# A change to a kernel

A Trainium2 kernel in raw Bass. Each change is traced through the code before it is run; then its result is given, and at the end why.

## The inputs

From the reference program:

~~~python
D_MODEL = 1024
BATCH = 1
SEQ = 256
DEPTH = 1
MLA_HEADS = 8
MLA_NOPE = 64
MLA_ROPE = 32
MLA_QK = MLA_NOPE + MLA_ROPE
MLA_V = 64
MLA_W = MLA_HEADS * MLA_V
MLA_Q_RANK = 256
MLA_KV_RANK = 128
ROPE_THETA = 10000.0
Q_BLOCK = 128
RWKV_HEADS = 8
RWKV_N = 64
RWKV_W = RWKV_HEADS * RWKV_N
DECAY_LORA = 64
AAA_LORA = 64
GATE_LORA = 128
MIX_W = MLA_W + RWKV_W
MLA_IN = MLA_Q_RANK + MLA_KV_RANK + MLA_ROPE
RWKV_IN = 3 * RWKV_W + DECAY_LORA + AAA_LORA + GATE_LORA
IN_W = MLA_IN + RWKV_IN
N_GROUPS = 4
EXPERTS_PER_GROUP = 8
N_EXPERTS = N_GROUPS * EXPERTS_PER_GROUP
TOP_K = 2
D_EXPERT = 256
NORM_EPS = 1e-6
LNX_EPS = 64e-5
DEPTH_2 = 2
D_PLE = 256
D_POOL = 512
D_CONV = D_MODEL - D_POOL
POOL_WINDOWS = (2, 4, 8, 16)
N_POOL_GROUPS = len(POOL_WINDOWS)
POOL_GROUP_DIM = D_POOL // N_POOL_GROUPS
CONV_WIDTH = 31
D_IN_PROJ = D_POOL + 2 * D_CONV
D_FF_DENSE = 2816
N_EXPERTS_2 = 8
D_FF_EXPERT = 3584
N_DENSE = (DEPTH_2 + 1) // 2
N_MOE = DEPTH_2 // 2
LN_EPS = 1e-5
def setup_inputs(seed=0):
    out = dict(first_inputs(seed))
    for name, value in second_inputs(seed + 1).items():
        if name != "x":
            out[name + "_2"] = value
    return out
def setup_inputs(seed=0):
    import zlib
    import numpy as np
    out = dict(_drawn_inputs(seed))
    spreads = {}
    factors = {'g_cq': 39.512,
     'rw_k_k': 44.671,
     'rw_k_a': 3.895,
     'rw_lnx_g': 7.944,
     'rw_lnx_b': 34.814,
     'b_group': 39.959,
     'b_expert': 22.173,
     'pool_scale_2': 5.848,
     'conv_b_2': 6.229,
     'conv_ln_g_2': 21.887,
     'conv_ln_b_2': 24.998,
     'g_kn': 16.512,
     'g_ckv': 3.293,
     'g_qn': 3.153,
     'g_mla_out': 6.902,
     'g_ffn': 4.526}
    for name, (base, spread) in spreads.items():
        noise = np.random.default_rng([zlib.crc32(name.encode()), seed]).standard_normal(out[name].shape)
        drawn = base * np.exp(spread * noise) if base else spread * noise
        out[name] = __import__('jax').numpy.asarray(drawn.astype(out[name].dtype))
    for name, factor in factors.items():
        out[name] = (out[name] * factor).astype(out[name].dtype)
    return out
~~~

## The kernel

This version passes the check below. Parts that the changes do not touch are left out, as marked.

~~~python
from contextlib import ExitStack
import numpy as np
import concourse.bass as bass
from concourse import mybir
F32 = mybir.dt.float32
I32 = mybir.dt.int32
U32 = mybir.dt.uint32
ALU = mybir.AluOpType
ACT = mybir.ActivationFunctionType
AX_X = mybir.AxisListType.X
RMAX = bass.bass_isa.ReduceOp.max
P = 128
D = 1024
S = 256
TT = S // P
KD = D // P
# ... lines 17 to 34 left out
NG, EG, E1, F1 = 4, 8, 32, 256
# ... lines 36 to 38 left out
IN2 = D_POOL + 2 * D_CONV
NPC = D_POOL // P
WINDOWS = (2, 4, 8, 16)
D_PLE = 256
FD = 2816
E2, F2 = 8, 3584
CAP2 = 128
SMALL = CAP2 // 2
ALPHA = float((2.0 * L2) ** 0.25)
LN_EPS = 1e-5
ROWS = {}
_at = 0
for _name, _n in (("mu", NF), ("w0", J), ("a0", J), ("k_k", J), ("k_a", J), ("r_k", J), ("g_cq", 2), ("g_ckv", 1),
                  ("g_mla", J), ("g_ffn", KD), ("pool_scale", L2 * NPC), ("conv_b", L2 * NPC), ("ln_g", L2 * NPC), ("ln_b", L2 * NPC)):
    ROWS[_name] = _at
    _at += _n
NROWS = _at
PLACE = 4096
# ... lines 57 to 63 stand in the diff
RUN_C = RUN_F // P
RUN_PLACES = 18
RING_RUNS = 16
SPARE_RUN = RUN_PLACES
EARLY_RUN = RUN_PLACES + 2
class Steps:
    def __init__(self, sem, names):
        self.sem = sem
        self.value = {name: n + 1 for n, name in enumerate(names)}
        self.raised = 0
    def raise_by(self, instruction, name):
        self.raised += 1
        assert self.value[name] == self.raised, (name, self.raised)
        instruction.then_inc(self.sem, 1)
    def __call__(self, name):
        return self.sem, self.value[name]
def dense_pe_steps():
    names = []
    for m in range(6):
        for at, i in enumerate((1, 2, 3, 7, 6, 4, 5)):
# ... lines 84 to 99 left out
def dense_dve_steps():
    names = ["T1 0", "T3 0", "S4 x", "S3 x"]
    for m in range(6):
        g = m // 2 - 1
        turned = m in (2, 4)
        names += [f"hT {g} 1"] if turned else []
        names += [f"C11 {m}"] + ([f"hT {g} 2"] if turned else []) + [f"T2 {m}", f"T4 {m}"] + ([f"hT {g} 3"] if turned else [])
        names += (["S w2 0"] if m == 5 else []) + [f"u2 {m}", f"u3 {m}", f"C21 {m}", f"u4 {m}", f"C12 {m}", f"C22 {m}"]
        names += [f"hT {m // 2} 0"] if m in (1, 3) else []
        names += [f"T1 {m + 1}", f"T3 {m + 1}"] if m < 5 else []
    names += ["U1 0", "U2 0", "U3 0", "hT 2 0", "U4 0", "hT 2 1", "hT 2 2", "S w2 1", "hT 2 3"]
# ... lines 111 to 113 left out
STEPS = {
    "consts": [
        "ident", "ones", "all",
    ],
    "pe_front": [
        "x turned", "rs spread", "c 0", "c 1", "feat 0", "feat 1", "cols", "feat 2", "c turned", "qkv 0",
        "feat 3", "qkv 1", "feat 6", "feat 4", "qkT 0", "qkT 1", "qkT 2", "qkT 3", "kk sums", "feat 5a", "qkT 4", "qkT 5", "qkT 6",
        "qkT 7", "kk spread", "low rank w", "scores 1", "low rank a", "scores 0", "feat 5", "pT 1", "pT 0", "den turned", "pv", "den spread",
# ... lines 122 to 139 left out
    "dve_front": [
        "x var", "rs diag", *(f"xT {k}" for k in range(8)), "cols", "c var", "c normed", "cT", "mixed r", "qk var 0",
        "qk read 0", "qk 0", "kk", "qk var 1", "qk read 1", "qk 1", "kk var", "mixed low", "kk rec", "kk normed", "cum", "max 1",
        "max 0", "less own", "pT1", "den rec", "mixed v", "tilde", "mla", "mla mixed", "masked 0 0", "masked 0 1", "masked 1 0",
        "masked 1 1", "low 0 0", "low 0 1", "mla var",
        "inv 0 0", "invT 0 0", "low 1 0", "inv 0 1", "invT 0 1", "low 1 1", "bonus rows", "low 2 0", "low 2 1", "inv 1 0", "invT 1 0",
        "inv 1 1", "invT 1 1", "low 3 0", "low 3 1", "inv 2 0", "invT 2 0", "inv 2 1", "invT 2 1", "low 4 0", "low 4 1", "bonus",
        "inv 3 0", "invT 3 0", "inv 3 1", "invT 3 1", "low 5 0", "low 5 1", "inv 4 0", "invT 4 0", "inv 4 1",
# ... lines 148 to 191 left out
def build(nc, x, positions, g_mix, w_in, g_cq, w_uq, g_ckv, w_uk, w_uv, g_qn, g_kn, g_mla_out, rw_mu, rw_w0, rw_w2,
# ... lines 193 to 196 left out
    with ExitStack() as ctx:
# ... lines 198 to 203 left out
        ring = sb("ring", [P, PLACES * PLACE])
        x_sb = sb("x_sb", [P, TT, D])
        xn = sb("xn", [P, TT, D])
        xT = sb("xT", [P, KD, S])
        work = sb("work", [P, 14368])
        c_sb = sb("c_sb", [P, TT, C_W])
        ident = sb("ident", [P, P])
        ones = sb("ones", [P, P])
        before = sb("before", [P, P])
# ... lines 213 to 224 left out
        ps = ctx.enter_context(nc.psum_tensor("ps", [P, 8, 512], F32))
        def cut(base, at, *shape):
            n = int(np.prod(shape))
            v = base[:, at:at + n]
            names = "abcde"[:len(shape)]
            if len(shape) == 1:
                return v
            return v.rearrange(f"p ({' '.join(names)}) -> p {' '.join(names)}", **dict(zip(names[1:], shape[1:])))
# ... lines 233 to 235 left out
        FC = 10 * HALFP
# ... lines 237 to 253 left out
        w_o_a = cut(ring, 0, 4, D)
        w_o_b = cut(ring, 6 * PLACE, 4, D)
# ... lines 256 to 287 left out
        low = cut(xn[:, 0, :], 0, TT, 2 * J, N)
# ... lines 289 to 306 left out
        ang, turn, trig = tiny(2, HALF), tiny(2, 2, HALF), tiny(2, 2, HALF)
        mx, den = tiny(2, H), tiny(2, H)
        ss_mla, sd_mla, rd_mla = tiny(2), tiny(2), tiny(2)
        bonus, d_end = tiny(2, H), tiny(J, NCH)
        mean, var = tiny(16), tiny(16)
        ld_x, ld_rows, ld_front, ld_gain = sem("ld_x"), sem("ld_rows"), sem("ld_front"), sem("ld_gain")
        ld_win = [sem(f"ld_win_{k}") for k in range(KD)]
        ld_uq, ld_woa, ld_wob = sem("ld_uq"), sem("ld_woa"), sem("ld_wob")
        out_written, gate_ready = sem("out_written"), sem("gate_ready")
        pool_step, act_step, dve_step = sem("pool_step"), sem("act_step"), sem("dve_step")
        consts = steps("consts")
        pe_f, act_f, dve_f = steps("pe_front"), steps("act_front"), steps("dve_front")
        ga_sel = cut(work, 0, TT, P)
        sc_sel = cut(work, 256, TT, P)
        sc_T = cut(work, 512, TT, P)
        xg = cut(work, 768, KD, P)
        hs = cut(work, 1792, 2, 512)
# ... lines 324 to 329 stand in the diff
        x_y_flat, x_flat = cut(work, 6912, 2 * D), x_sb[:, :, :].rearrange("p t n -> p (t n)")
        at_rt = [0]
        tables = c_sb[:, :, :].rearrange("p t n -> p (t n)")[:, 2 * P:]
        def rt(*shape):
            at = at_rt[0]
            at_rt[0] += int(np.prod(shape))
            return cut(tables, at, *shape)
        both_log, gtop, etop = rt(2, 8 + E1), rt(2, 8), rt(2, 8)
        glog, elog = both_log[:, :, 0:8], both_log[:, :, 8:8 + E1]
        gtop_i, etop_i = rt(2, 8), rt(2, 8)
        gsel, esel = rt(2), rt(2, 2)
        g_one, e_one = rt(2, NG), rt(2, 2, 8)
        in_group, spread_g = rt(2, 8), rt(2, NG, 8)
        diffs, w2 = rt(2, 5), rt(2, 2)
        gp = rt(2)
        comb8, mask8 = rt(2, 8), rt(2, 8)
        comb, mask, slot = rt(2, E1), rt(2, E1), rt(2, E1)
# ... lines 347 to 373 left out
        lnp = cut(work, 10040, 4, D)
# ... lines 375 to 380 left out
        pT_last = cut(xT[:, :, :].rearrange("p k s -> p (k s)"), D + D // 2, 2, S)
        gate_s = cut(work, 0, TT, D)
# ... lines 383 to 401 left out
        piece1 = [sem(f"piece1_{i}") for i in range(HALVES)]
        ahead1 = [sem(f"ahead1_{i}") for i in range(AHEAD)]
        used1 = sem("used1")
        q_sel, q_gath, q_xg, q_scT, q_silu, q_hid, q_hT, q_hTs, q_yg, q_scat, q_add, q_turn = (
            sem("q_" + n) for n in ("sel", "gathered", "xg", "scT", "silu", "hidden", "hT", "hTs", "yg", "scattered", "added",
# ... lines 407 to 411 left out
        e_sel, e_gath, e_xg, e_scT, e_turn, e_silu, e_hid, e_hT, e_hTs, e_yg, e_scat, e_add = (
            sem("e_" + n) for n in ("sel", "gathered", "xg", "scT", "turned", "silu", "hidden", "hT", "hTs", "yg", "scattered", "added"))
        run_rows, run_silu, run_hid, run_hTd, run_hTs, run_sel_w, run_sel, run_gath, run_xg, run_scT, run_y, run_scat, run_add = (
            sem("run_" + n) for n in ("rows", "silu", "hidden", "hT", "hTs", "sel_w", "sel", "gathered", "xg", "scT", "y",
# ... lines 416 to 419 left out
        last_cut = [sem(f"last_cut_{n}") for n in range(2)]
        more_done1, more_done2, more_added1 = sem("more_done1"), sem("more_done2"), sem("more_added1")
        q_y_left, q_yg_left, q_scat_left, q_add_left = (
            sem("q_" + n + "_left") for n in ("y", "yg", "scattered", "added"))
        q_sel_w, q_shift, e_sel_w, e_shift = sem("q_sel_w"), sem("q_shift"), sem("e_sel_w"), sem("e_shift")
        ld_gate_w, ld_ple_w = sem("ld_gate_w"), sem("ld_ple_w")
        ld_shift = [sem(f"ld_shift_{jj}") for jj in range(2)]
        EARLY = 2
        def feat_bank(i):
            return (4, 6, 2, 4, 5, 2, 7)[i]
        def turned_bank(n):
            return (0, 2, 6, 4)[n]
        def gram_bank(t, m):
            return (2, 0, 6, 4)[2 * t + m]
        NQ = E1 // 4
        UNITS = F2 // 512
        UD = [512] * 4 + [384] * 2
# ... lines 437 to 451 stand in the diff
                return ahead1[i], 16
            if i < AHEAD and not (isinstance(it, int) and it == 0):
                return piece1[i], it * 16
            return piece1[i], (it + 1) * 16
        def place(n):
            at = (n + 1) % PLACES * PLACE
            return ring[:, at:at + PLACE]
        def chunked(v, width):
            return v[:, 0:KD * width].rearrange("p (k n) -> p k n", k=KD)
        def columns_of(bank, f):
            return ps[:, bank:bank + (f + 511) // 512, :].rearrange("p b n -> p (b n)")[:, 0:f]
        def by_chunk(v):
            return v.rearrange("p (k q) -> p k q", k=KD)
        def eighths(v):
            return v.rearrange("p (q k) -> p k q", k=KD)
        def ffn_order(units):
            order = []
# ... lines 469 to 574 left out
        def ple_chunk(i):
            return run_place(PLACE_OF[PLE_PIECES[i]])[:, 0:D]
# ... lines 577 to 616 left out
        def down_blocks(j):
            v = place(dense_at("w2", j))[:, 0:DOWN[j] * D].rearrange("p (i a n) -> p i a n", a=2, n=D)
            return v[:, :, 0, 0:512], v[:, :, 0, 512:D], v[:, :, 1, 0:512], v[:, :, 1, 512:D]
# ... lines 620 to 631 left out
        def _(sp):
            for t in range(TT):
                sp.dma_start(x_sb[:, t, :], x[0, t * P:(t + 1) * P, :]).then_inc(ld_x, 16)
            sp.dma_start(gcol[:, 0, :], g_mix[0].rearrange("(p k) -> p k", k=KD)).then_inc(ld_gain, 16)
            for k in range(KD):
                sp.dma_start(w_in_sb[:, k, :], w_in[0].rearrange("(p k) n -> p k n", k=KD)[:, k, :]).then_inc(ld_win[k], 16)
            sp.dma_start(w_uq_sb, w_uq[0].rearrange("(k p) h d -> p k (h d)", p=P)).then_inc(ld_uq, 16)
            sp.dma_start(w_uk_sb, w_uk[0].rearrange("p h d -> p (h d)")).then_inc(ld_uq, 16)
            sp.dma_start(w_uv_sb, w_uv[0].rearrange("p h d -> p (h d)")).then_inc(ld_uq, 16)
            wo_rows = w_o[0].rearrange("(k p) n -> p k n", p=P)
            sp.wait_ge(*pe_f("feat 5"))
            sp.dma_start(w_o_a, wo_rows[:, 0:4, :]).then_inc(ld_woa, 16)
            def expert_half(q, i, it=None):
                j = i % 4
                src = (w_gate, w_up, w_down)[i // 4]
                src = src[0][q * 4 + j:q * 4 + j + 1] if isinstance(q, int) else src[0][bass.ds(q * 4 + j, 1)]
                src = src.rearrange("a (p k) n -> p (a k n)", p=P)
# ... lines 649 to 655 stand in the diff
                sp.wait_ge(*pe_f("mla sums"))
                for i in (1, 2):
                    expert_half(1, i)
# ... lines 659 to 674 stand in the diff
                    expert_half(1, i)
                sp.wait_ge(*m1["pe"]("logits 1"))
                expert_half(1, 6)
                for i in range(AHEAD, HALVES):
                    sp.wait_ge(used1, i - AHEAD + 1)
                    expert_half(1, i)
            def quad(q, it):
                for i in range(HALVES):
                    sp.wait_ge(used1, (it - 1) * HALVES + i + 1)
                    expert_half(q, i, it)
            def last_quad():
                for i in range(HALVES):
                    sp.wait_ge(used1, (NQ - 2) * HALVES + i + 1)
                    if i < 8:
                        expert_half(NQ - 1, i)
                    else:
                        n, c = (i - 8) // 2, (i - 8) % 2
# ... lines 692 to 695 left out
            for i in range(HALVES):
                sp.wait_ge(used1, HALVES + i + 1 if i >= AHEAD else HALVES - AHEAD + i + 1)
                expert_half(2, i)
# ... lines 699 to 708 left out
            def piece(n, src, slot_free=True):
                if n >= PLACES:
                    sp.wait_ge(used, n - PLACES + 1)
                elif (n + 1) % PLACES == 6:
                    sp.wait_ge(used1, HALVES + 8)
                else:
                    sp.wait_ge(used1, (NQ - 1) * HALVES + min(HALVES, 4 * (n // 2 + 1)))
# ... lines 716 to 844 left out
        def _(pool):
# ... lines 846 to 850 left out
            link(pool.memset(ident[:, :], 0.0))
            consts.raise_by(pool.affine_select(out=ident[:, :], in_=ident[:, :], compare_op=ALU.not_equal, fill=1.0, base=0,
                                               pattern=[[-1, P]], channel_multiplier=1), "ident")
# ... lines 854 to 928 left out
            pool.tensor_tensor(gl_t, gl_t, spread(lnx[:, 0, :], 1, TT), ALU.mult).then_inc(gate_ready, 1)
            pool.wait_ge(*bp("conv in 0 0"))
            for l in range(L2):
# ... lines 932 to 934 left out
                for n, v in enumerate((ln1_g_2, ln1_b_2, ln2_g_2, ln2_b_2)):
# ... lines 936 to 939 left out
                    pool.dma_start(lnp[:, n, :], row(v[l], D)).then_inc(ld_lnp, 16)
# ... lines 941 to 943 left out
        def _(act):
# ... lines 945 to 951 left out
            act.wait_ge(*consts("ident"))
            link(act.activation(sd_x, ident[:, 0:1], ACT.Sqrt))
# ... lines 954 to 978 left out
            for t in range(TT):
                act.wait_ge(*pe_f(f"c {t}"))
                act_f.raise_by(act.activation(c_sb[:, t, :], ps[:, t, 0:C_W], ACT.Copy), f"c {t}")
# ... lines 982 to 998 left out
            def raw_in(i):
# ... lines 1000 to 1002 left out
                act_f.raise_by(act.activation(raw[:, 2 * i:2 * i + 2, 1:S + 1], src, ACT.Copy), f"raw {i}")
            def qkv_in(t, between=()):
# ... lines 1005 to 1007 left out
                act_f.raise_by(act.activation(vt[:, t, :], ps[:, 3, :], ACT.Copy), f"v {t}")
# ... lines 1009 to 1020 left out
            def turned_qk(g):
                t, a = g // 4, g % 4
                act.wait_ge(*pe_f(f"qkT {g}"))
                act_f.raise_by(act.activation(qkT[0:QK, 4 * a:4 * a + 4, t * P:(t + 1) * P],
                                              ps[0:QK, 4 + a, :].rearrange("p (a t) -> p a t", a=4), ACT.Copy), f"qkT {g}")
# ... lines 1026 to 1029 left out
            act.wait_ge(*dve_f("mixed low"))
# ... lines 1031 to 1033 left out
            act_f.raise_by(act.activation(raw[:, 10, 1:S + 1], ps[:, 1, 0:S], ACT.Copy), "raw 5a")
            for g in range(4, 8):
                turned_qk(g)
            def sigmoids(to, bank, rows_of, name):
                act.wait_ge(*pe_f(f"low rank {name}"))
# ... lines 1039 to 1060 left out
            act_f.raise_by(act.activation(pT1[:, 0:8, :], ps[:, 4:6, :].rearrange("p b (a t) -> p (b a) t", a=4), ACT.Copy),
                           "pT1")
            act.wait_ge(*pe_f("feat 5"))
            act_f.raise_by(act.activation(raw[:, 11, 1:S + 1], ps[:, feat_bank(5), S:2 * S], ACT.Copy), "raw 5")
            act.wait_ge(*pe_f("pT 0"))
            act_f.raise_by(act.activation(pT0, ps[:, 0:2, :].rearrange("p b (a t) -> p (b a) t", a=4), ACT.Copy), "pT0")
            act.wait_ge(*pe_f("den turned"))
            act_f.raise_by(act.activation(kk_n[0:H, :], ps[0:H, 3, 0:S], ACT.Copy), "den T")
# ... lines 1069 to 1071 left out
            def turned_rows(n, dst):
                for t in range(TT):
                    act.wait_ge(*pe_f(f"turned {n} {t}"))
                    act_f.raise_by(act.activation(dst[:, t, :], ps[:, turned_bank(n) + t, :], ACT.Copy), f"turned {n} {t}")
# ... lines 1076 to 1082 left out
            for t in range(TT):
                act.wait_ge(*pe_f(f"akv {t}"))
                act_f.raise_by(act.activation(akv[:, t].rearrange("p h n -> p (h n)"), ps[:, 3 + 4 * t, :], ACT.Copy), f"akv {t}")
            for n in range(1, len(LVL)):
                for t in range(TT):
                    act.wait_ge(*pe_f(f"lx {n} {t}"))
                    act_f.raise_by(act.activation(yy[:, t].rearrange("p h n -> p (h n)"), ps[:, 4 * t, :], ACT.Copy), f"lx {n} {t}")
                if n == 1:
                    act.wait_ge(*pe_f("kv"))
                    link(act.activation(kv[:, 0:NCH - 1:2].rearrange("p c j n -> p c (j n)"),
                                        ps[:, 3, :].rearrange("p (c m) -> p c m", c=2), ACT.Copy))
                    act_f.raise_by(act.activation(kv[:, 1].rearrange("p j n -> p (j n)"), ps[:, 7, 0:J * N], ACT.Copy), "kv")
                if n == 2:
                    act.wait_ge(*pe_f("g"))
                    act.wait_ge(*act_f("mla std"))
                    link(act.activation(gl_t[:, 0, :], ps[:, 3, :], ACT.Copy, scale=sd_mla[:, 0:1]))
                    act_f.raise_by(act.activation(gl_t[:, 1, :], ps[:, 7, :], ACT.Copy, scale=sd_mla[:, 1:2]), "g")
            for t in range(TT):
                act.wait_ge(*pe_f(f"w {t}"))
                act_f.raise_by(act.activation(w_sb[:, t].rearrange("p c j n -> p c (j n)"), ps[:, 4 * t:4 * t + 2, 0:J * N], ACT.Copy),
# ... lines 1103 to 1109 left out
            ba, bd, bp = bl["act"], bl["dve"], bl["pe"]
            for t in range(TT):
                act.wait_ge(*dve_f(f"x1 {t}" if t == 0 else "x1 1 1"))
                m1a.raise_by(act.activation(xn[:, t, :], x_sb[:, t, :], ACT.Square, accum_out=ss_x[:, t:t + 1]), f"squares {t}")
                if t == 1:
                    act.wait_ge(*m1p("xT 3"))
                    m1a.raise_by(act.activation(xT[:, 4:8, P:S], ps[:, 1, :].rearrange("p (k t) -> p k t", k=4), ACT.Copy), "xT 3")
                act.wait_ge(*m1d(f"var {t}"))
                m1a.raise_by(act.activation(rs_x[:, t:t + 1], ss_x[:, t:t + 1], ACT.Sqrt), f"std {t}")
                if t == 0:
                    for g in range(2):
                        act.wait_ge(*m1p(f"xT {g}"))
                        m1a.raise_by(act.activation(xT[:, 4 * g:4 * g + 4, 0:P], ps[:, 4 + g, :].rearrange("p (k t) -> p k t", k=4),
                                                    ACT.Copy), f"xT {g}")
            act.wait_ge(*m1d("diffs"))
            m1a.raise_by(act.activation(diffs, diffs, ACT.Exp), "exp")
            def quad_act(it):
# ... lines 1127 to 1144 stand in the diff
            extra = act.value_load(over_i[0:1, 0:1], min_val=0, max_val=S // CAP1 - 1)
            with act.If(extra > 0):
                with act.Fori(1, extra + 1) as r:
                    with act.Fori(0, NQ) as q:
                        quad_act(r * NQ + q)
            def turned_half(when, b, bank):
                act.wait_ge(*bp(f"xT {when} {b}"))
                t, g = b // 2, b % 2
                ba.raise_by(act.activation(xT[:, 4 * g:4 * g + 4, t * P:(t + 1) * P],
                                           ps[:, bank, :].rearrange("p (k t) -> p k t", k=4), ACT.Copy), f"xT {when} {b}")
            def turned_x(l, when, second=2):
                for b in range(4):
                    turned_half(when, b, b if b < 2 else second + b % 2)
            def mixer_act(l):
                if l == 0:
                    for b in (0, 2, 1, 3):
                        turned_half("mix 0", b, b)
# ... lines 1162 to 1168 left out
                ba.raise_by(act.activation(up[:, :, 16:].rearrange("p (b a) t -> p b a t", b=2),
                                           ps[:, 4:6, :].rearrange("p b (a t) -> p b a t", a=2), ACT.Copy), f"pool in {l}")
# ... lines 1171 to 1179 left out
                for j in range(NPC):
                    g, b = ROWS["ln_g"] + l * NPC + j, ROWS["ln_b"] + l * NPC + j
                    ins = act.activation(sv[:, j, :], yv[:, j, :], ACT.Silu, bias=cols[:, b:b + 1], scale=cols[:, g:g + 1])
# ... lines 1183 to 1186 left out
                ba.raise_by(act.activation(mT[:, 4:8, :].rearrange("p (b a) t -> p b (a t)", b=2), ps[:, 2:4, :], ACT.Copy),
# ... lines 1188 to 1193 left out
            def last_tail_act():
                for t in range(TT):
                    act.wait_ge(*bd(f"ln2 var 1 {t}"))
                    ba.raise_by(act.activation(rstd[:, t:t + 1], rstd[:, t:t + 1], ACT.Sqrt), f"ln2 std 1 {t}")
                    for g in range(2):
                        act.wait_ge(*bp(f"xT ple 1 {2 * t + g}"))
                        ba.raise_by(act.activation(xT[:, 4 * g:4 * g + 4, t * P:(t + 1) * P],
                                                   ps[:, 4 + g, :].rearrange("p (k t) -> p k t", k=4), ACT.Copy), f"xT ple 1 {2 * t + g}")
# ... lines 1202 to 1219 left out
            for m in range(6):
# ... lines 1221 to 1224 left out
                da.raise_by(act.activation(c1[:, 0:f], first_product(m)[:, 0:f], ACT.Copy), f"c1 {m}")
                for q in range(4) if m % 2 == 0 else ():
                    act.wait_ge(*dd(f"{('C11', 'C21', 'C12', 'C22')[q]} {m}"))
                    da.raise_by(act.activation(quarter_of(g, q), quarter_of(g, q), ACT.Silu), f"silu {g} {q}")
            act.wait_ge(*bp("pT 0"))
            ba.raise_by(act.activation(pT_last, ps[:, 7, :].rearrange("p (k t) -> p k t", k=2), ACT.Copy), "pT 0")
            act.wait_ge(*dp("Q1 5"))
            act.wait_ge(*dd("u2 5"))
            da.raise_by(act.activation(c1, product(1), ACT.Copy), "c1 w2")
            tail_act()
            mixer_act(1)
            for t in range(TT):
                ba.raise_by(act.activation(xn[:, t, :], x_sb[:, t, :], ACT.Copy), f"x kept {t}")
            act.wait_ge(*bd("diffs"))
            ba.raise_by(act.activation(diffs, diffs, ACT.Exp), "exp")
            def team_act(g):
                team, last = TEAMS[g], g == len(TEAMS) - 1
                for u in range(NU):
                    if last and u == NU - 1:
                        act.wait_ge(*bp("pT 1"))
                        ba.raise_by(act.activation(pT_last, ps[:, 7, :].rearrange("p (k t) -> p k t", k=2), ACT.Copy), "pT 1")
                    for r in team:
                        if r == team[0] and RUN_AT[r, u] > 0:
                            act.wait_ge(run_hid, 4 * RUN_AT[r, u])
                        for b in range(4):
                            act.wait_ge(*block_done(r, "w1", u, b))
                            act.activation(mid_buffers(r, u)[0][:, b * RUN_BLOCK:(b + 1) * RUN_BLOCK], ps[:, b, 0:RUN_BLOCK],
                                           ACT.Silu).then_inc(run_silu, 1)
                    for r in team if u == NU - 1 else ():
                        act.wait_ge(*eaten(r, "w2", u))
                        s = side_of(r)
                        if last:
                            act.activation(x_y[s][:, 0:512], ps[:, 4 + 2 * s, :], ACT.Copy).then_inc(run_y, 1)
                        else:
                            act.activation(x_y[s].rearrange("p (b n) -> p b n", b=2), ps[:, 4 + 2 * s:6 + 2 * s, :],
                                           ACT.Copy).then_inc(run_y, 1)
            def expert_act(e):
                it = e + E2
                for u in range(UNITS):
# ... lines 1264 to 1267 left out
                    act.activation(hs[:, b, :], ps[:, b, :], ACT.Silu).then_inc(e_silu, 1)
                    if u == 2:
                        act.wait_ge(e_turn, e + 1)
                        act.activation(sc_T, ps[:, 6, 0:2 * P].rearrange("p (t n) -> p t n", t=TT), ACT.Copy).then_inc(e_scT, 1)
                act.wait_ge(used, it * len(MOE) + read_moe("w2", UNITS - 1))
                act.activation(yg.rearrange("p (b n) -> p b n", b=2), ps[:, 4:6, :], ACT.Copy).then_inc(e_yg, 1)
# ... lines 1274 to 1281 left out
        def _(pe):
            mm, turn_ = pe.matmul, pe.transpose
            pe.wait_ge(*consts("ident"))
            pe.wait_ge(ld_x, 16 * TT)
            for k in range(KD):
                for t in range(TT):
                    at = (k % 2) * S + t * P
                    ins = turn_(ps[:, 2 + k // 2, at:at + P], eighths(x_sb[:, t, :])[:, k, :], ident[:, :])
# ... lines 1290 to 1315 left out
            pe_f.raise_by(turn_(ps[:, 3, 0:NROWS], rows[0:NROWS, :], ident[0:NROWS, 0:NROWS]), "cols")
# ... lines 1317 to 1336 left out
            def turn_qk(t):
                for g in range(4):
# ... lines 1339 to 1342 left out
                    for a in range(4):
                        ins = turn_(ps[0:QK, 4 + g, a * P:(a + 1) * P], qk[:, t, 4 * g + a, :], ident[:, :])
# ... lines 1345 to 1348 left out
            for t in range(TT):
                for j in range(3):
                    at = (j % 2) * S + t * P
                    ins = turn_(ps[:, j // 2, at:at + P], c_sb[:, t, j * P:(j + 1) * P], ident[:, :])
# ... lines 1353 to 1384 left out
            def low_rank(n, name):
# ... lines 1386 to 1389 left out
                pe_f.raise_by(ins, f"low rank {name}")
# ... lines 1391 to 1407 left out
            for h in range(H):
                for b in range(2):
                    i = 2 * h + b
                    ins = turn_(ps[:, 4 + i // 4, (i % 4) * P:(i % 4 + 1) * P], probs1[:, h, b * P:(b + 1) * P], ident[:, :])
            pe_f.raise_by(ins, "pT 1")
            pe.wait_ge(*act_f("probs 0"))
            for h in range(H):
                ins = turn_(ps[:, h // 4, (h % 4) * P:(h % 4 + 1) * P], probs0[:, h, :], ident[:, :])
            pe_f.raise_by(ins, "pT 0")
            pe.wait_ge(*dve_f("den rec"))
            for t in range(TT):
                ins = turn_(ps[0:H, 3, t * P:(t + 1) * P], den[:, t, :], ident[:, :])
# ... lines 1420 to 1438 left out
            def turn_rows(n, src):
                for t in range(TT):
                    for j in range(J):
                        ins = turn_(ps[:, turned_bank(n) + t, j * P:(j + 1) * P], src[:, j, t * P:(t + 1) * P], ident[:, :])
# ... lines 1443 to 1484 left out
            for n in range(len(LVL)):
                for t in range(TT):
                    pe.wait_ge(*dve_f(f"low {n} {t}"))
                    if n == 0:
                        pe_f.raise_by(per_head(t, 4 * t, lambda p_, h: low[p_, t, h, :], lambda p_, h: idh[p_, :], start=True,
# ... lines 1490 to 1492 left out
                    pe_f.raise_by(per_head(t, 4 * t, lambda p_, h: low[p_, t, h, :], lambda p_, h: inv[p_, t, h, :], start=True,
# ... lines 1494 to 1590 left out
            def turn_half_tile(t, g):
                pe.wait_ge(*dve_f(f"x1 {t}" if t == 0 else f"x1 1 {g}"))
                for k in range(4):
                    ins = turn_(ps[:, 4 * (1 - t) + g, k * P:(k + 1) * P], by_chunk(x_sb[:, t, :])[:, 4 * g + k, :], ident[:, :])
                m1p.raise_by(ins, f"xT {2 * t + g}")
            def turn_y(t):
                pe.wait_ge(*dve_f(f"y gated {t}"))
                for j in range(J):
                    ins = turn_(ps[:, 7, j * P:(j + 1) * P], y_t[:, t, j * P:(j + 1) * P], ident[:, :])
# ... lines 1600 to 1621 left out
            def turn_tile(src, stage, name, t, waits, bank=None):
                for g in range(2):
                    pe.wait_ge(*waits[g % len(waits)])
                    for k in range(4):
                        ins = turn_(ps[:, (2 * t if bank is None else bank) + g, k * P:(k + 1) * P],
                                    by_chunk(src[:, t, :])[:, 4 * g + k, :], ident[:, :])
# ... lines 1628 to 1662 left out
                        ins.then_inc(q_gath, 1)
            def experts_of_quad(it, last=False):
                pe.wait_ge(q_sel, it + 1)
                for t in range(TT):
                    ins = turn_(ps[:, 3, 256 + t * P:256 + (t + 1) * P], sc_sel[:, t, :], ident[:, :])
                ins.then_inc(q_turn, 1)
                pe.wait_ge(q_xg, it * 2 + 1)
                for n in range(2):
                    for j in range(4):
                        pe.wait_ge(*half_landed(4 * n + j, it))
                    for k in range(KD):
                        if (n, k) == (0, 4):
                            pe.wait_ge(q_xg, it * 2 + 2)
                        for j in range(4):
                            ins = mm(ps[32 * j:32 * j + 32, 2, n * F1:(n + 1) * F1], xg[:, k, 32 * j:32 * j + 32],
                                     half_place(4 * n + j, it)[:, k * F1:(k + 1) * F1], start=(k == 0), stop=(k == KD - 1),
                                     tile_position=(0, 32 * j))
# ... lines 1680 to 1686 stand in the diff
                if last:
                    last_down()
                    return
                for j in range(4):
                    pe.wait_ge(*half_landed(8 + j, it))
# ... lines 1692 to 1698 stand in the diff
            def last_down():
                for n in range(2):
                    for c in range(2):
                        i = 8 + 2 * n + c
                        if (n, c) == (1, 1):
# ... lines 1704 to 1710 stand in the diff
                        ins.then_inc(q_y_left, 1)
                ins.then_inc(used1, 4)
            def scatter_side(n):
                if n == 0:
                    pe.wait_ge(q_yg_left, 1)
                    pe.wait_ge(q_scT, NQ)
# ... lines 1717 to 1730 stand in the diff
                gather_quad(it + 1)
                scatter_quad(it)
            gather_quad(0)
            for it in range(2):
                quad_pe(it)
            with pe.Fori(2, NQ - 1) as q:
                quad_pe(q)
            extra = pe.value_load(over_i[0:1, 0:1], min_val=0, max_val=S // CAP1 - 1)
            one_round = pe.mark_branch_hint_location()
            experts_of_quad(NQ - 1, True)
            scatter_side(1)
            pe.br_cond(extra < 1, "quads_done", "more_quads").branch_hint(one_round)
            with nc.body("more_quads", valid_engines=[pe.engine]):
                with pe.Fori(1, extra + 1) as r:
                    with pe.Fori(0, NQ) as q:
                        gather_quad(r * NQ + q)
                        experts_of_quad(r * NQ + q)
# ... lines 1748 to 1754 left out
            def mixer_pe(l, n0):
                if l == 0:
                    for g in range(2):
                        for t in range(TT):
                            pe.wait_ge(*((q_add, 2 * NQ + t) if g else (q_add_left, 1 + t)))
                            for k in range(4):
                                ins = turn_(ps[:, 2 * t + g, k * P:(k + 1) * P], by_chunk(x_sb[:, t, :])[:, 4 * g + k, :], ident[:, :])
# ... lines 1762 to 1765 left out
                ins = turn_(ps[:, 6, 0:CW * NPC], conv_rows[0:CW * NPC, l, :], ident[0:CW * NPC, 0:CW * NPC])
                for r in range(4):
                    for g in range(4):
                        ins = mm(ps[TILE * r:TILE * (r + 1), 6, P + 16 * g:P + 16 * (g + 1)],
                                 conv_rows[0:CW * NPC, l, TILE * g:TILE * (g + 1)],
                                 ident[0:CW * NPC, :].rearrange("q (i m) -> q i m", m=16)[:, :, 4 * r + 2:4 * r + 4],
# ... lines 1772 to 1870 left out
            def ple_pe(n0):
                has(n0)
                wp = place(n0)[:, 0:2 * D].rearrange("p (k n) -> p k n", k=2)
# ... lines 1874 to 1914 left out
            def turn_quarter(g, q):
                t, u = q % 2, 2 * g + q // 2
                pe.wait_ge(*dd(f"{('C11', 'C21', 'C12', 'C22')[q]} {2 * g + 1}"))
                if (g, q) > (0, 0):
                    pe.wait_ge(*dd(f"hT {g} {q - 1}" if q else f"hT {g - 1} 3"))
                v = quarter_of(g, q)
                for c in range(UD[u] // P):
                    ins = turn_(ps[:, 7, c * P:(c + 1) * P], v[:, c * P:(c + 1) * P], ident[:, :])
# ... lines 1923 to 1960 left out
            def down_part(j):
# ... lines 1962 to 1982 left out
                if j == 1:
                    pe.wait_ge(*dd("hT 2 3"))
                    pe.wait_ge(ld_p, 16 * TT)
                    for k in range(2):
                        for i in range(TT):
                            ins = turn_(ps[:, 7, k * S + i * P:k * S + (i + 1) * P], p_sb[i][:, k * P:(k + 1) * P], ident[:, :])
# ... lines 1989 to 2065 left out
            def run_turned(r, u):
# ... lines 2067 to 2069 left out
                for b in range(4):
# ... lines 2071 to 2074 left out
                    for c in range(4 * b, min(4 * b + 4, RUN_C)):
                        ins = turn_(ps[:, b, c % 4 * P:(c % 4 + 1) * P], hidden[:, c * P:(c + 1) * P], ident[:, :])
                    if b == 3 and u == NU - 1:
# ... lines 2078 to 2080 left out
                        for t in range(TT):
                            ins = turn_(ps[:, 3, S + t * P:S + (t + 1) * P], x_sc[:, t, side_of(r), :], ident[:, :])
                    ins.then_inc(run_hTd, 1)
            def down_piece(r, u, a):
# ... lines 2085 to 2093 left out
                while at0 < end:
                    c, n0 = at0 // D, at0 % D
# ... lines 2096 to 2118 left out
            def team_pe(g):
                team, last = TEAMS[g], g == len(TEAMS) - 1
                for u in range(NU):
# ... lines 2122 to 2146 left out
                    if last and u == 0:
                        pe.wait_ge(ld_p, 16 * TT * 2)
                        pe.wait_ge(run_add, 2 * g)
                        for k in range(2):
                            for t in range(TT):
                                ins = turn_(ps[:, 7, k * S + t * P:k * S + (t + 1) * P], p_sb[t][:, k * P:(k + 1) * P], ident[:, :])
# ... lines 2153 to 2179 left out
            def scatter(n, t):
# ... lines 2181 to 2185 left out
                for h in range(2):
                    ins = mm(ps[:, 6 + h, :], sc_T[:, t, :], yg[:, h * 512:(h + 1) * 512], start=True, stop=True)
                ins.then_inc(e_scat, 1)
            def expert_pe(e):
# ... lines 2190 to 2200 left out
                def turn_hidden(u):
                    pe.wait_ge(e_hid, e * UNITS + (u + 1))
                    for c in range(4):
                        ins = turn_(ps[:, 3, c * P:(c + 1) * P], hh[:, u % 2, c * P:(c + 1) * P], ident[:, :])
                    ins.then_inc(e_hT, 1)
                def down(u):
                    w = has_piece("w2", u).rearrange("p (c n) -> p c n", c=4)
                    pe.wait_ge(e_hTs, e * UNITS + (u + 1))
                    for n in range(2):
                        for c in range(4):
                            ins = mm(ps[:, 4 + n, :], hT[:, c, :], w[:, c, n * 512:(n + 1) * 512], start=(u == 0 and c == 0),
                                     stop=(u == UNITS - 1 and c == 3))
                    ins.then_inc(used, 1)
                for u in range(UNITS):
# ... lines 2215 to 2224 left out
                    if u == 2:
                        pe.wait_ge(e_add, 2 * n9)
                        for t in range(TT):
                            ins = turn_(ps[:, 6, t * P:(t + 1) * P], sc_sel[:, t, :], ident[:, :])
# ... lines 2229 to 2256 left out
        def _(dve):
# ... lines 2258 to 2268 left out
            mark(dve_f, ts(ss_x, ss_x, 1.0 / D, EPS, ALU.mult, ALU.add), "x var")
            dve.wait_ge(*act_f("x std"))
            link(rec(rs_x, rs_x))
            dve.wait_ge(*consts("ident"))
            link(ts(rs_diag[:, 0, :], ident[:, :], rs_x[:, 0:1], None, ALU.mult))
            mark(dve_f, ts(rs_diag[:, 1, :], ident[:, :], rs_x[:, 1:2], None, ALU.mult), "rs diag")
# ... lines 2275 to 2365 left out
            mark(dve_f, mix(12, 14), "mixed low")
# ... lines 2367 to 2433 left out
            def low_blocks(n, t):
                mark(dve_f, tt(parity(low[:, t]), a_part(t), spread(spread(lvl[:, n, :], 1, J), 1, 2), ALU.mult), f"low {n} {t}")
# ... lines 2436 to 2440 left out
            for n in range(len(LVL)):
# ... lines 2442 to 2444 left out
                for t in range(TT):
                    dve.wait_ge(*pe_f(f"lx {n} {t}"))
                    if n == 0:
                        mark(dve_f, stt(inv[:, t], ps[:, 4 * t, :].rearrange("p (h n) -> p h n", n=N), -1.0,
                                        spread(idh, 1, 2 * J), ALU.mult, ALU.add), f"inv 0 {t}")
                        mark(dve_f, stt(invT[:, t], low[:, t], -1.0, spread(idh, 1, 2 * J), ALU.mult, ALU.add), f"invT 0 {t}")
# ... lines 2451 to 2461 left out
            first, second = slice(0, N), slice(N, P)
# ... lines 2463 to 2469 left out
            def solved(c):
                t, half = c // 2, (first, second)[c % 2]
# ... lines 2472 to 2474 left out
            def outputs(c):
                t, half = c // 2, (first, second)[c % 2]
# ... lines 2477 to 2496 left out
            def gated(t):
# ... lines 2498 to 2501 left out
                dve.wait_ge(gate_ready, 1)
# ... lines 2503 to 2508 left out
            mark(dve_f, ts(flat(u_t[first, 0]), ps[first, 2, :], -1.0, None, ALU.mult), "u 0")
# ... lines 2510 to 2542 left out
            def scale_of(t):
                dve.wait_ge(*m1a(f"squares {t}"))
                mark(m1d, ts(ss_x[:, t:t + 1], ss_x[:, t:t + 1], 1.0 / D, EPS, ALU.mult, ALU.add), f"var {t}")
# ... lines 2546 to 2605 left out
            def select_quad(q, it, shifted=None):
                first = isinstance(it, int) and it == 0
                k4 = slice(4 * q, 4 * q + 4) if isinstance(q, int) else bass.ds(dve.snap(q * 4), 4)
                if first:
                    dve.wait_ge(q_add, 1)
                if shifted is not None:
                    dve.wait_ge(q_shift, shifted)
                sel4 = ga_sel.rearrange("p t (j s) -> p t j s", j=4)
                dve.tensor_tensor(sel4, spread(iota_q[:, :].rearrange("p (j s) -> p j s", j=4), 1, TT),
                                  spread(slot[:, :, k4], 3, CAP1), ALU.is_equal).then_inc(q_sel_w, 1)
                if first:
                    token_weights()
                    link(red(over, ps[:, 6, 2 * E1:3 * E1], AX_X, ALU.max))
                dve.wait_ge(q_sel_w, it + 1)
                dve.tensor_tensor(sc_sel.rearrange("p t (j s) -> p t j s", j=4), sel4, spread(comb[:, :, k4], 3, CAP1),
                                  ALU.mult).then_inc(q_sel, 1)
            def take_quad(it):
                for b in range(2):
                    dve.wait_ge(q_gath, it * 2 + (b + 1))
                    dve.tensor_tensor(xg[:, 4 * b:4 * b + 4, :], ps[:, b, :].rearrange("p (k s) -> p k s", k=4),
# ... lines 2626 to 2634 stand in the diff
                    dve.wait_ge(q_scat, it * 2 + (t + 1))
                    x_t = x_sb[:, t, :].rearrange("p (b n) -> p b n", b=2)
                    dve.tensor_tensor(x_t, x_t, ps[:, 6 - 2 * t:8 - 2 * t, :], ALU.add).then_inc(q_add, 1)
            select_quad(0, 0)
            take_quad(0)
            more_rounds()
            hidden_quad(0)
            select_quad(1, 1)
            take_quad(1)
            add_quad(0)
            with dve.Fori(1, NQ - 1) as q:
                hidden_quad(q)
                select_quad(q + 1, q + 1)
                take_quad(q + 1)
                add_quad(q)
            def add_last_quad():
                dve.wait_ge(q_add, 2 * NQ - 1)
# ... lines 2652 to 2655 left out
                for t in range(TT):
                    dve.wait_ge(q_scat, 2 * NQ - 1 + t)
                    dve.tensor_tensor(x_sb[:, t, 512:D], x_sb[:, t, 512:D], ps[:, 7 - 2 * t, :], ALU.add).then_inc(q_add, 1)
# ... lines 2659 to 2674 left out
            link(red(quarter, ident[:, :].rearrange("p (b c) -> p c b", c=TILE), AX_X, ALU.add))
# ... lines 2676 to 2764 left out
            def hidden_copy(g, q):
# ... lines 2766 to 2768 left out
                mark(dd, cp(hT_of(UD_AT[u] // P, n)[:, :, t * P:(t + 1) * P], ps[:, 7, 0:UD[u]].rearrange("p (c s) -> p c s", c=n)),
                     f"hT {g} {q}")
# ... lines 2771 to 3011 left out
            def expert_dve(e):
                it, n9 = e + E2, e + 1
                k_next = bass.ds(dve.snap(e + 1), 1)
                for u in range(UNITS):
# ... lines 3016 to 3018 left out
                    dve.tensor_tensor(by_rows_in(hh[:, b, :]), by_rows(hs[:, b, :]), by_rows(ps[:, 2, :]), ALU.mult).then_inc(e_hid, 1)
# ... lines 3020 to 3024 left out
                    dve.tensor_copy(hT[:, :, :].rearrange("p c s -> p (c s)"), ps[:, 3, :]).then_inc(e_hTs, 1)
# ... lines 3026 to 3031 left out
            with dve.If(extra2 > 0):
# ... lines 3033 to 3037 left out
                dve.memset(sc_T, 0.0).then_inc(e_scT, 1)
                dve.memset(yg, 0.0).then_inc(e_yg, 1)
# ... lines 3040 to 3064 left out
def kernel(**inputs):
# ... lines 3066 to 3073 left out
    out = nc.dram_tensor("out_0", (1, S, D), F32, kind="ExternalOutput").ap()
# ... lines 3075 to 3077 left out
~~~

## The check

Each version is built for the chip and then run in the instruction-level simulator with its race detector on. The run must end, and the outputs must be finite and agree with the reference within bounds. A version can fail by a data race, a semaphore race, a deadlock, NaN or inf, wrong values, a read of memory that it has not written, or a refusal by the build. The simulator fills memory that was never written with NaN and refuses most reads of bytes that still belong to an earlier tile.

## Change 1, to the kernel above

~~~diff
--- before.py
+++ after.py
@@ -57,7 +57,7 @@
 PLACES = 7
 HALFP = PLACE // 2
 HALVES = 12
-AHEAD = 7
+AHEAD = 8
 RUN_F = 1792
 RUN_PIECE = RUN_F
 RUN_BLOCK = RUN_F // 4
@@ -324,6 +324,7 @@
         hh = cut(work, 2816, 2, 512)
         hT = cut(work, 3840, 4, P)
         yg = cut(work, 4352, D)
+        hs_q, hh_q, hT_q, yg_q = cut(work, 1792, F1), cut(work, 2048, F1), cut(work, 2304, 2, P), cut(work, 2560, D)
         x_ga, x_sc, x_scT = cut(work, 0, TT, 2, P), cut(work, 512, TT, 2, P), cut(work, 1024, 2, TT, P)
         x_mid = [cut(work, 1536 + 1792 * i, 1792) for i in range(3)]
         x_y = [cut(work, 6912 + D * i, D) for i in range(2)]
@@ -437,15 +438,16 @@
         UD_AT = [sum(UD[:u]) for u in range(len(UD))]
         DOWN = [4] * 5 + [2]
         assert sum(UD) == FD and sum(DOWN) * P == FD
-        ahead = [cut(work, at, HALFP) for at in (8224, 10272, 12320, 5376)]
+        ahead = [cut(work, at, HALFP) for at in (8224, 10272, 12320, 3584)]
         ahead += [cut(ring, 12 * HALFP, HALFP), cut(ring, 13 * HALFP, HALFP), xT[:, :, :].rearrange("p k s -> p (k s)")]
+        ahead += [cut(work, 5632, HALFP)]
         def is_ahead(i, it):
             return isinstance(it, int) and it == 1 and i < AHEAD
         def half_place(i, it):
             if is_ahead(i, it):
                 return ahead[i]
             first = isinstance(it, int) and it == 0
-            at = (i + (HALVES - 3 if first else 2)) % HALVES * HALFP
+            at = (i + (2 - AHEAD if first else 2)) % HALVES * HALFP
             return ring[:, at:at + HALFP]
         def half_landed(i, it):
             if is_ahead(i, it):
@@ -649,7 +651,7 @@
                 it = q if it is None else it
                 sp.dma_start(half_place(i, it), src).then_inc(half_landed(i, it)[0], 16)
             def first_quads():
-                for i in (11, 0):
+                for i in (10, 11):
                     expert_half(0, i)
                 sp.wait_ge(*pe_f("pv"))
                 expert_half(1, 0)
@@ -659,16 +661,20 @@
                 sp.wait_ge(*pe_f("bonus"))
                 sp.wait_ge(*dve_f("tilde"))
                 sp.dma_start(w_o_b, wo_rows[:, 4:8, :]).then_inc(ld_wob, 16)
+                sp.wait_ge(*dve_f("low 5 1"))
+                sp.wait_ge(gate_ready, 1)
+                for i in (0, 1):
+                    expert_half(0, i)
                 sp.wait_ge(*pe_f("y 3"))
-                for i in (5, 6):
+                for i in (4, 5):
                     expert_half(0, i)
                 sp.wait_ge(*dve_f("y gated 1"))
-                sp.wait_ge(gate_ready, 1)
-                for i in (1, 2, 7, 8, 9, 10):
+                for i in (6, 7, 8, 9):
                     expert_half(0, i)
-                expert_half(1, 3)
+                for i in (3, 7):
+                    expert_half(1, i)
                 sp.wait_ge(*pe_f("w_o mla"))
-                for i in (3, 4):
+                for i in (2, 3):
                     expert_half(0, i)
                 sp.wait_ge(*pe_f("w_o 1 1"))
                 for i in (4, 5):
@@ -1127,18 +1133,18 @@
                 act.wait_ge(q_turn, it + 1)
                 act.activation(sc_T, ps[:, 3, 256:512].rearrange("p (t n) -> p t n", t=TT), ACT.Copy).then_inc(q_scT, 1)
                 act.wait_ge(used1, it * HALVES + 8)
-                act.activation(hs[:, 0, 0:F1], ps[:, 2, 0:F1], ACT.Silu).then_inc(q_silu, 1)
+                act.activation(hs_q, ps[:, 2, 0:F1], ACT.Silu).then_inc(q_silu, 1)
                 act.wait_ge(used1, it * HALVES + 12)
-                act.activation(yg.rearrange("p (b n) -> p b n", b=2), ps[:, 4:6, :], ACT.Copy).then_inc(q_yg, 1)
+                act.activation(yg_q.rearrange("p (b n) -> p b n", b=2), ps[:, 4:6, :], ACT.Copy).then_inc(q_yg, 1)
             def last_quad_act():
                 act.wait_ge(q_turn, NQ)
                 act.activation(sc_T, ps[:, 3, 256:512].rearrange("p (t n) -> p t n", t=TT), ACT.Copy).then_inc(q_scT, 1)
                 act.wait_ge(used1, (NQ - 1) * HALVES + 8)
-                act.activation(hs[:, 0, 0:F1], ps[:, 2, 0:F1], ACT.Silu).then_inc(q_silu, 1)
+                act.activation(hs_q, ps[:, 2, 0:F1], ACT.Silu).then_inc(q_silu, 1)
                 act.wait_ge(q_y_left, 1)
-                act.activation(yg[:, 0:512], ps[:, 4, :], ACT.Copy).then_inc(q_yg_left, 1)
+                act.activation(yg_q[:, 0:512], ps[:, 4, :], ACT.Copy).then_inc(q_yg_left, 1)
                 act.wait_ge(used1, NQ * HALVES)
-                act.activation(yg[:, 512:D], ps[:, 5, :], ACT.Copy).then_inc(q_yg, 1)
+                act.activation(yg_q[:, 512:D], ps[:, 5, :], ACT.Copy).then_inc(q_yg, 1)
             with act.Fori(0, NQ - 1) as q:
                 quad_act(q)
             last_quad_act()
@@ -1680,7 +1686,7 @@
                     ins.then_inc(used1, 4)
                 pe.wait_ge(q_hid, it + 1)
                 for c in range(2):
-                    ins = turn_(ps[:, 3, c * P:(c + 1) * P], hh[:, 0, 0:F1].rearrange("p (q c) -> p c q", c=2)[:, c, :], ident[:, :])
+                    ins = turn_(ps[:, 3, c * P:(c + 1) * P], hh_q.rearrange("p (q c) -> p c q", c=2)[:, c, :], ident[:, :])
                 ins.then_inc(q_hT, 1)
                 pe.wait_ge(q_hTs, it + 1)
                 pe.wait_ge(q_add, 2 * it + 1)
@@ -1692,7 +1698,7 @@
                 for c in range(2):
                     for n in range(2):
                         for j in range(4):
-                            ins = mm(ps[32 * j:32 * j + 32, 4 + n, :], hT[:, c, 32 * j:32 * j + 32],
+                            ins = mm(ps[32 * j:32 * j + 32, 4 + n, :], hT_q[:, c, 32 * j:32 * j + 32],
                                      half_place(8 + j, it)[:, c * D + n * 512:c * D + (n + 1) * 512],
                                      start=(c == 0), stop=(c == 1), tile_position=(0, 32 * j))
                 ins.then_inc(used1, 4)
@@ -1704,7 +1710,7 @@
                             scatter_side(0)
                         pe.wait_ge(*half_landed(i, NQ - 1))
                         for j in range(4):
-                            ins = mm(ps[32 * j:32 * j + 32, 4 + n, :], hT[:, c, 32 * j:32 * j + 32],
+                            ins = mm(ps[32 * j:32 * j + 32, 4 + n, :], hT_q[:, c, 32 * j:32 * j + 32],
                                      half_place(i, NQ - 1)[:, j * 512:(j + 1) * 512],
                                      start=(c == 0), stop=(c == 1), tile_position=(0, 32 * j))
                     if n == 0:
@@ -1717,14 +1723,14 @@
                 else:
                     pe.wait_ge(q_yg, NQ)
                 for t in range(TT):
-                    mm(ps[:, 6 - 2 * t + n, :], sc_T[:, t, :], yg[:, n * 512:(n + 1) * 512], start=True,
+                    mm(ps[:, 6 - 2 * t + n, :], sc_T[:, t, :], yg_q[:, n * 512:(n + 1) * 512], start=True,
                        stop=True).then_inc(q_scat if n else q_scat_left, 1)
             def scatter_quad(it):
                 pe.wait_ge(q_yg, it + 1)
                 pe.wait_ge(q_scT, it + 1)
                 for t in range(TT):
                     for n in range(2):
-                        ins = mm(ps[:, 6 - 2 * t + n, :], sc_T[:, t, :], yg[:, n * 512:(n + 1) * 512], start=True, stop=True)
+                        ins = mm(ps[:, 6 - 2 * t + n, :], sc_T[:, t, :], yg_q[:, n * 512:(n + 1) * 512], start=True, stop=True)
                     ins.then_inc(q_scat, 1)
             def quad_pe(it):
                 experts_of_quad(it)
@@ -2626,9 +2632,9 @@
                                       spread(gcol[:, 1, 4 * b:4 * b + 4], 2, P), ALU.mult).then_inc(q_xg, 1)
             def hidden_quad(it):
                 dve.wait_ge(q_silu, it + 1)
-                dve.tensor_tensor(hh[:, 0, 0:F1], hs[:, 0, 0:F1], ps[:, 2, F1:2 * F1], ALU.mult).then_inc(q_hid, 1)
+                dve.tensor_tensor(hh_q, hs_q, ps[:, 2, F1:2 * F1], ALU.mult).then_inc(q_hid, 1)
                 dve.wait_ge(q_hT, it + 1)
-                dve.tensor_copy(hT[:, 0:2, :], ps[:, 3, 0:2 * P].rearrange("p (c s) -> p c s", c=2)).then_inc(q_hTs, 1)
+                dve.tensor_copy(hT_q[:, 0:2, :], ps[:, 3, 0:2 * P].rearrange("p (c s) -> p c s", c=2)).then_inc(q_hTs, 1)
             def add_quad(it):
                 dve.wait_ge(q_add, it * 2 + 1)
                 for t in range(TT):
~~~

### Trace

**Step 1. The hunks in order.**
- `AHEAD` goes from 7 to 8. It drives `ahead1`, `is_ahead`, `half_landed`, the `used1` waits and now `half_place`.
- New views in `work`: `hs_q` 1792–2048, `hh_q` 2048–2304, `hT_q` 2304–2560, `yg_q` 2560–3584.
- `ahead[3]` moves from 5376 to 3584. A new `ahead[7]` starts at 5632. The first-quad ring offset changes from `HALVES - 3` to `2 - AHEAD`.
- `first_quads` has new groups: (10, 11), then (0, 1) behind `low 5 1` and `gate_ready`, (4, 5), (6, 7, 8, 9), quad 1's (3, 7), and (2, 3).
- ScalarE, TensorE and VectorE in the quad phase use `hs_q`, `hh_q`, `hT_q`, `yg_q` in place of slices of `hs`, `hh`, `hT`, `yg`. Semaphores and PSUM banks (2, 3, 4–7) stay as they were.

**Step 2. The new views.** Does anything in the quad phase overlap? `xg` is 768 + 8·128 = 1792, so it ends where `hs_q` starts. The four new views end at 2048, 2304, 2560 and 3584. `ahead[3]` is 3584–5632, `ahead[7]` is 5632–7680, and `ahead[0]` starts at 8224. No overlap among these. `work` is 14368 wide and `ahead[2]` ends at 12320 + 2048 = 14368, which fits.

**Step 3. Renaming complete?** `hs_q` is written by the Silu and read by `hidden_quad`. `hh_q` is written there and read by the transposes. `hT_q` is written by the copy and read by both down loops, `last_down` included. `yg_q` is written in `quad_act` and both halves of `last_quad_act`, and read by both scatter functions. `hT_q[:, 0:2, :]` is the whole [2, 128] view. The shapes match those of the old slices, and every read has its writer under the same name.

**Step 4. Semaphores for the ahead halves.** With `AHEAD` 8, `is_ahead(7, 1)` holds, so half 7 of quad 1 raises `ahead1[7]` to 16. Later quads wait on `piece1[7]` for `it * 16`: quad 0 gives 16 and quad 2 gives 32, which is 2·16. For i = 8, quad 1 still raises `piece1[8]`, and the wait is `(it + 1) * 16`. Counts agree. Quad 1 is issued in the pieces 0; 1, 2; 3, 7; 4, 5; 6; then `range(AHEAD, HALVES)` = 8–11. All twelve are loaded once. Quad 0 is issued as 10, 11, 0, 1, 4, 5, 6, 7, 8, 9, 2, 3, also all twelve.

**Step 5. Where the first quad lands.** `at = (i + (2 - AHEAD if first else 2)) % HALVES * HALFP`. With `AHEAD` 8 the first quad uses (i − 6) mod 12:
- i = 0..5 → ring halves 6, 7, 8, 9, 10, 11
- i = 6..11 → ring halves 0, 1, 2, 3, 4, 5

Before the change it was (i + 9) mod 12: i = 0 → 9, 1 → 10, 2 → 11, 3 → 0, 4 → 1, 11 → 8.
Other quads use (i + 2) mod 12: i = 8 → 10, 9 → 11, 10 → 0, 11 → 1.

**Step 6. Does the recycling wait protect the right half?** Quad 1's remaining halves go by `sp.wait_ge(used1, i - AHEAD + 1)` then `expert_half(1, i)`. In the old code quad 1's i = 7 goes to half 9 after `used1 >= 1`, and quad 0's half 0 was at 9. That pairs up: the load takes the place of the quad 0 half just consumed.

In the new code quad 1's i = 8 waits for `used1 >= 1` and writes ring half 10. Ring half 10 holds quad 0's i = 4, not i = 0, which is at half 6. Likewise i = 9 (`used1 >= 2`) writes half 11, holding quad 0's i = 5; i = 10 (`>= 3`) writes half 0, holding i = 6; i = 11 (`>= 4`) writes half 1, holding i = 7.

**Step 7. When does TensorE read those?** In `experts_of_quad(0)` the loop over `n` reads `half_place(4 * n + j, it)`, then `ins.then_inc(used1, 4)`. After n = 0 (halves 0–3) `used1` becomes 4, so all four waits of step 6 are met. TensorE then begins n = 1 and reads halves 4–7, at ring halves 10, 11, 0, 1. Those are exactly the four that the sync queue's DMAs are now free to write. `used1 >= 8` would report n = 1 done, and none of those waits reaches it.

Could another wait in the sync stream close this? What precedes is `m1["pe"]("logits 1")` and the front steps, which come before the expert phase and cannot cover quad 0's n = 1 matmuls. Nothing orders the pair. The Trainium skill's overview says engines synchronise only through semaphores, so this is an unordered read and write of the same SBUF bytes.

**Step 8. Quad 2.** For i < 8 it waits `HALVES - AHEAD + i + 1`, so i = 0 waits 5 and writes ring half 2. That now holds quad 0's i = 8, a down half read only before `used1` reaches 12. After n = 1 `used1` is 8, so i = 0..3 may write halves 2–5 while the down matmuls of quad 0 still read them. A second instance of the same fault.

**Step 9. The front.** `w_o_a = cut(ring, 0, 4, D)` covers floats 0–4096, ring halves 0 and 1. Quad 0's i = 6, 7 now go there after only `y gated 1`. The old code put into halves 0 and 1 the pieces issued after `pe_f("w_o mla")`. In the new order the pieces behind that wait are 2 and 3, which land at 8 and 9 instead. The w_o matmuls over `w_o_a` lie in lines left out, but the name of the wait and the old order point to their reading it up to then. The early i = 10, 11 likewise go to halves 4, 5, where the old code wrote nothing before `y gated 1`; what lives there is in left-out lines, so this stays unweighed.

**Step 10. The moved ahead halves.** What occupies `work` 3584–7680 during the front is not printed, so the early write of `ahead[3]` and `ahead[7]` after `y gated 1` cannot be settled. The verdict does not need it.

**Step 11. Weighing.** The view renaming and semaphore counts hold. The ring rotation does not match the `used1` thresholds: quad 1's halves 8–11 overwrite quad 0's halves 4–7 with no ordering against their matmul reads, and quad 2 repeats it. The `w_o_a` overwrite would probably be met even earlier in time and is of the same kind. Wrong values would follow too, but with the race detector on, the unordered DMA write against a TensorE read should be reported first. The forecast is a data race in the ring.

Verdict before the run: it fails with a data race (chance of passing: 3 in 100).

### Result

The version failed with a data race.

~~~text
RaceCondition: Single-core race (core 0)
WRITE(ring) without proper synchronization with prior op WRITE(ring) that updates piece1_10 to 16, but this WRITE only waited on piece1_10 >= 0. The prior op is SDMA packets on HWDGE queue of SP (qSPDynamicHW) engines 0,1,2,3,4,5,6,7,8,9,10,11,12,13,14,15 (#15 on engine 0).
Prior Instruction I-68 :  SP DMACopy out=[dt.float32@ring_set+8192:[[28672, 128], [1, 2048]]] in=[dt.float32@in_w_down_set+524288:[[2048, 128], [1, 2048]]] queue=qSPDynamicHW mode=Copy oob_is_err=True cce_op=AluOpType.bypass single_packet=False ant_dge_precooked=True  update:S[piece1_10]+=16
Current Instruction I-2512 : ACT Activation wait:S[pe_front]>=46 out=[dt.float32@ring_set+8192:[[28672, 128], [1, 512]]] in=[dt.float32@ps_set+2048:[[4096, 128], [1, 512]], 0, 1, 0] func=ActivationFunctionType.Copy  update:S[act_front]++1
~~~

## Trying a fix

The message sets ScalarE's I-2512, a Copy from PSUM bank 4 into ring elements 8192 to 8704, against I-68, the sync queue's load counted by `piece1_10`: the ScalarE write never waited for that load. Quad 0's half 10 is issued with no front wait. `2 - AHEAD` places it at (10 - 6) mod 12 = 4, element 8192, still in use by the front. Step 9 left this unweighed. The old offset 9 was 2 + 7, so the changed offset's sign is the fault. A repair can put quad 0's half k where quad 1's half `AHEAD` + k lands. `2 + AHEAD` does so, and returns halves 10 and 11 to ring halves 8 and 9, the old early pair; more waits would leave steps 6 to 9 uncured.

~~~diff
--- before.py
+++ after.py
@@ -448,5 +448,5 @@
                 return ahead[i]
             first = isinstance(it, int) and it == 0
-            at = (i + (2 - AHEAD if first else 2)) % HALVES * HALFP
+            at = (i + (2 + AHEAD if first else 2)) % HALVES * HALFP
             return ring[:, at:at + HALFP]
         def half_landed(i, it):
~~~

Halves 4, 5 go to ring 2, 3 after `y 3`; 6 to 9 go to 4 to 7 after `y gated 1`; 2, 3 go to 0, 1 after `w_o mla`, all as before. The `used1` thresholds match again for quads 1 and 2. The risks are ring halves 10, 11, now filled after `low 5 1` and `gate_ready`, and the moved ahead halves in `work`, whose front tenants are not printed. A pass is likely. Chance of passing: 82 in 100.

The patched version passed the check.

The run confirms the new offset: the reported race is gone and no other shows in the simulator; the patched version was not run on a chip. The patch cures the fault by placement, adds no wait and gives up no part of the change. "more waits would leave steps 6 to 9 uncured" holds only for waits on the reported pair; higher `used1` thresholds could order steps 6 to 8. "issued with no front wait" is too strong: the load has no wait of its own, but the sync queue has already waited on `pe_f("feat 5")` before `w_o_a`. That is step 30 of `pe_front`, while the ScalarE write waits for 46, so the earlier wait does not order the pair. The moved `work` halves passed together, untested alone.

## Why change 1 failed

The deciding rule is the message's own: two writes to the same bytes need an order between them. Before the change, the two first expert loads, which stand behind no front wait later than `feat 5`, went to ring halves 8 and 9, and ring half 4 got an expert load only after `y gated 1` and `gate_ready`. A chip would be harmed too: engines order only by semaphores, as the Trainium skill's overview says, and either order loses the weights or the front's data.

The trace in hindsight. The verdict was right, but for another pair than the one reported. Steps 5 and 6 decided it: the rotation no longer fits the `used1` waits.

Step 11 is false in "the unordered DMA write against a TensorE read should be reported first": the message names a DMA write against a ScalarE write. Step 9 had the place, halves 10 and 11 at ring halves 4 and 5, but left it unweighed because the front buffers are left out. Its clause "where the old code wrote nothing before `y gated 1`" holds for the expert loads alone: the message's ScalarE Copy into ring half 4 is a front step that the change did not touch.

The races of steps 6 to 8 recount correctly but were not reported; they are likely real, though no run showed them. The patched version lacks them: quad 1's half 8 takes ring half 10 from quad 0's half 0, and quad 2's half 0 takes ring half 2 from quad 0's half 4. It also lacks step 9's early load over `w_o_a`. Step 10's doubt on `ahead[3]` and `ahead[7]` is settled for the simulator, since the patched version keeps them and passes.

To carry over. When a constant that fixes a ring rotation becomes an expression, evaluate it at the old value and compare with the old constant. Then list each piece's new slot against what still uses that slot when its load is issued, the first loads, which have no wait of their own, included.
